# A change to a kernel

A Trainium2 kernel in Tile. Each change is traced through the code before it is run; then its result is given, and at the end why.

## The inputs

From the reference program:

~~~python
D_MODEL = 1024
BATCH = 1
SEQ = 512
DEPTH = 2
SSD_HEADS = 16
SSD_HEAD_DIM = 64
SSD_INNER = SSD_HEADS * SSD_HEAD_DIM
SSD_GROUPS = 2
SSD_STATE = 128
SSD_CONV = 4
SSD_CHUNK = 128
SSD_CONV_CH = SSD_INNER + 2 * SSD_GROUPS * SSD_STATE
SB_HEADS = 16
SB_HEAD_DIM = 64
SB_INNER = SB_HEADS * SB_HEAD_DIM
SB_BLOCK = 128
HY_SPLITS = [SSD_INNER, SSD_INNER + SSD_CONV_CH, SSD_INNER + SSD_CONV_CH + SSD_HEADS,
             SSD_INNER + SSD_CONV_CH + SSD_HEADS + SB_INNER,
             SSD_INNER + SSD_CONV_CH + SSD_HEADS + 2 * SB_INNER]
HY_IN_COLS = SSD_INNER + SSD_CONV_CH + SSD_HEADS + 3 * SB_INNER
HY_MIX = SSD_INNER + SB_INNER
ML_HEADS = 8
ML_QK_DIM = 64
ML_V_DIM = 128
ML_QK = ML_HEADS * ML_QK_DIM
ML_V = ML_HEADS * ML_V_DIM
ML_CHUNK = 128
ML_GATE_CAP = 15.0
ML_SPLITS = [ML_QK, 2 * ML_QK, 2 * ML_QK + ML_V, 2 * ML_QK + 2 * ML_V,
             2 * ML_QK + 2 * ML_V + ML_HEADS]
ML_IN_COLS = 2 * ML_QK + 2 * ML_V + 2 * ML_HEADS
D_FF = 2816
def setup_inputs(seed: int = 0) -> dict:
    key = jax.random.key(seed)
    ks = jax.random.split(key, 24)
    f32 = jnp.float32
    nrm = lambda kk, shape, s: jax.random.normal(kk, shape, f32) * s
    dt0 = jnp.exp(jax.random.uniform(ks[5], (N_EVEN, SSD_HEADS), f32, math.log(1e-3), math.log(1e-1)))
    return {
        "x": nrm(ks[0], (BATCH, SEQ, D_MODEL), 1.0),
        "norm_w": 1.0 + nrm(ks[1], (DEPTH, 2, D_MODEL), 0.02),
        "hy_in_w": nrm(ks[2], (N_EVEN, D_MODEL, HY_IN_COLS), D_MODEL ** -0.5),
        "ssd_conv_w": nrm(ks[3], (N_EVEN, SSD_CONV, SSD_CONV_CH), SSD_CONV ** -0.5),
        "ssd_conv_b": nrm(ks[4], (N_EVEN, SSD_CONV_CH), 0.02),
        "ssd_dt_bias": dt0 + jnp.log(-jnp.expm1(-dt0)),
        "ssd_a_log": jnp.log(jax.random.uniform(ks[6], (N_EVEN, SSD_HEADS), f32, 1.0, 16.0)),
        "ssd_d": 1.0 + nrm(ks[7], (N_EVEN, SSD_HEADS), 0.02),
        "ssd_norm_w": 1.0 + nrm(ks[8], (N_EVEN, SSD_INNER), 0.02),
        "sb_q_norm_w": 1.0 + nrm(ks[9], (N_EVEN, SB_HEAD_DIM), 0.02),
        "sb_k_norm_w": 1.0 + nrm(ks[10], (N_EVEN, SB_HEAD_DIM), 0.02),
        "hy_out_w": nrm(ks[11], (N_EVEN, HY_MIX, D_MODEL), HY_MIX ** -0.5),
        "ml_in_w": nrm(ks[12], (N_ODD, D_MODEL, ML_IN_COLS), D_MODEL ** -0.5),
        "ml_i_b": nrm(ks[13], (N_ODD, ML_HEADS), 0.01),
        "ml_f_b": jnp.linspace(3.0, 6.0, ML_HEADS, dtype=f32) + nrm(ks[14], (N_ODD, ML_HEADS), 0.02),
        "ml_norm_w": 1.0 + nrm(ks[15], (N_ODD, ML_V), 0.02),
        "ml_out_w": nrm(ks[16], (N_ODD, ML_V, D_MODEL), ML_V ** -0.5),
        "ffn_up_w": nrm(ks[17], (DEPTH, D_MODEL, 2 * D_FF), D_MODEL ** -0.5),
        "ffn_conv_w": nrm(ks[18], (DEPTH, FFN_CONV, 2 * D_FF), FFN_CONV ** -0.5),
        "ffn_conv_b": nrm(ks[19], (DEPTH, 2 * D_FF), 0.02),
        "ffn_down_w": nrm(ks[20], (DEPTH, D_FF, D_MODEL), D_FF ** -0.5),
    }
def setup_inputs(seed=0):
    import zlib
    import numpy as np
    out = dict(_drawn_inputs(seed))
    spreads = {}
    factors = {'ssd_conv_b': 2.804,
     'ssd_d': 6.142,
     'ssd_norm_w': 4.189,
     'sb_q_norm_w': 8.0,
     'sb_k_norm_w': 8.0,
     'ml_i_b': 8.0,
     'ml_norm_w': 7.594,
     'ffn_conv_b': 3.175}
    for name, (base, spread) in spreads.items():
        noise = np.random.default_rng([zlib.crc32(name.encode()), seed]).standard_normal(out[name].shape)
        drawn = base * np.exp(spread * noise) if base else spread * noise
        out[name] = __import__('jax').numpy.asarray(drawn.astype(out[name].dtype))
    for name, factor in factors.items():
        out[name] = (out[name] * factor).astype(out[name].dtype)
    return out
~~~

## The kernel

This version passes the check below. Parts that the changes do not touch are left out, as marked.

~~~python
import heapq
import math
import re
import numpy as np
import concourse.bass as bass
import concourse.tile as tile
from concourse import mybir
F32 = mybir.dt.float32
F32R = mybir.dt.float32r
AF = mybir.ActivationFunctionType
ALU = mybir.AluOpType
AX = mybir.AxisListType
PSUM = bass.MemoryType.PSUM
P = 128
T = 512
NB = 4
KD = 8
EPS = 1e-6
NEG = -1e30
FF = 22
DFF = 2816
def _feat(w):
    k, n = w.shape
    return list(w.reshape(k // P, P, n // P, P).transpose(2, 1, 0, 3))
def _tok(w):
    return list(w.reshape(4, 2, P, -1).transpose(0, 2, 1, 3))
# ... lines 27 to 61 left out
def _ffn_units(i, l):
    u = []
    up = _feat(i["ffn_up_w"][l])
    for j in range(FF):
        u += [up[j], up[FF + j]]
    dn = i["ffn_down_w"][l]
    parts = [_feat(dn[a:b]) for a, b in DOWN]
    for c in range(8):
        u += [p[c] for p in parts]
    return u
DOWN = [(0, 1024), (1024, 2048), (2048, 2816)]
X = lambda kind, *ns: [(kind, n) for n in ns]
# ... lines 74 to 88 left out
STEPS = {"ssd": 10, "att": 6, "kqv": 6}
L1_ORDER = [("k", 0), ("q", 0), ("k", 1), ("q", 1), ("v", 0), ("k", 2), ("q", 2), ("k", 3), ("q", 3), ("v", 1)] + [
    ("o", n) for n in range(8)]
def _consts():
    a = np.arange(P)
    ident = np.eye(P)
    tri = (a[:, None] <= a[None, :]).astype(float)
    ones = np.ones((P, P))
    mask_s = np.where(a[None, :] >= a[:, None], 0.0, NEG)
    mask_a = np.where(a[None, :] < a[:, None], 0.0, NEG)
    sel = np.zeros((P, 16))
    sel[a[:16], a[:16]] = 1.0
    sel[32 + a[:16], a[:16]] = 1.0
    scan = np.concatenate([np.zeros((P, 384)), (a[None, :] >= a[:, None]).astype(float)], axis=1)
    return np.concatenate([ident, tri, scan, ones, mask_s, sel, -sel], axis=1).astype(np.float32)
C_ID, C_TRI, C_SCAN, C_ONE, C_MS, C_SEL, C_NSEL, C_N = 0, 128, 256, 768, 896, 1024, 1040, 1056
def _params(i):
    cols, off = [], {}
    def add(name, a):
        off[name] = sum(c.shape[1] for c in cols)
        cols.append(a)
# ... lines 110 to 118 left out
    add("wq", col(np.tile(i["sb_q_norm_w"][0], 2)))
    add("wk", col(np.tile(i["sb_k_norm_w"][0], 2)))
# ... lines 121 to 128 left out
class View:
    def __init__(self, base, shape, chain=()):
        self.base, self.shape, self.chain = base, tuple(shape), chain
    def _then(self, shape, method, *args, **kw):
        return View(self.base, shape, self.chain + ((method, args, kw),))
    def __getitem__(self, idx):
        idx = idx if isinstance(idx, tuple) else (idx,)
        shape = []
        for i, d in enumerate(self.shape):
            if i >= len(idx):
                shape.append(d)
            elif isinstance(idx[i], slice):
                shape.append(len(range(*idx[i].indices(d))))
        return self._then(shape, "__getitem__", idx if len(idx) > 1 else idx[0])
    def rearrange(self, pattern, **sizes):
        side = lambda t: [x.strip("()").split() for x in re.findall(r"\([^)]*\)|\S+", t)]
        left, right = (side(t) for t in pattern.split("->"))
        known = dict(sizes)
        for names, d in zip(left, self.shape):
            have = math.prod(known[n] for n in names if n in known)
            for n in names:
                if n not in known:
                    known[n] = d // have
        return self._then([math.prod(known[n] for n in names) for names in right], "rearrange", pattern, **sizes)
    def bitcast(self, dt):
        return self._then(self.shape, "bitcast", dt)
    def unsqueeze(self, i):
        return self._then(self.shape[:i] + (1,) + self.shape[i:], "unsqueeze", i)
    def broadcast_to(self, shape):
        return self._then(shape, "broadcast_to", shape)
    def real(self):
        ap = self.base.real() if isinstance(self.base, VTile) else self.base
        for method, args, kw in self.chain:
            ap = getattr(ap, method)(*args, **kw)
        return ap
class VTile:
    def __init__(self, pool, shape, dt, tag, name, bufs):
        self.pool, self.shape, self.dt, self.tag, self.name, self.bufs = pool, shape, dt, tag, name, bufs
        self.psum = pool.space == PSUM
        self.made = None
    def real(self):
        if self.made is None:
            kw = {"tag": self.tag, "bufs": self.bufs} if self.tag else {}
            self.made = self.pool.real.tile(list(self.shape), self.dt, name=self.name, **kw)
        return self.made
class Pool:
    def __init__(self, real, bufs, space=None):
        self.real, self.bufs, self.space = real, bufs, space
    def tile(self, shape, dt, tag=None, name=None, bufs=None):
        t = VTile(self, tuple(shape), dt, tag, name, bufs or self.bufs)
        return View(t, shape)
# ... lines 180 to 182 left out
    def __init__(self, rec, name):
        self.rec, self.name = rec, name
    def __getattr__(self, method):
        return lambda *args, **kw: self.rec.add(self.name, method, args, kw)
LATENCY = {("scalar", "vector"): 131, ("vector", "scalar"): 128, ("vector", "vector"): 127, ("scalar", "scalar"): 140,
           ("scalar", "tensor"): 270, ("vector", "tensor"): 202, ("tensor", "scalar"): 197, ("tensor", "vector"): 197}
TABLES = {AF.Exp: 1, AF.Tanh: 1, AF.Sigmoid: 2, AF.Silu: 3}
class Recorder:
    def __init__(self):
        self.calls = []
        for e in ("tensor", "vector", "scalar", "gpsimd", "sync"):
            setattr(self, e, Engine(self, e))
    def add(self, engine, method, args, kw):
        c = Call()
        c.engine, c.method, c.args, c.kw, c.i = engine, method, args, kw, len(self.calls)
        views = [a for a in args if isinstance(a, View)] + [a for a in kw.values() if isinstance(a, View)]
        c.outs, c.ins = views[:1], views[1:]
        c.func = next((a for a in args if a in TABLES), None) if method == "activation" else None
        c.cost = self.cost(c)
        self.calls.append(c)
    @staticmethod
    def cost(c):
        out = c.outs[0]
        n = math.prod(out.shape[1:])
        psum = any(isinstance(v.base, VTile) and v.base.psum for v in c.ins)
        if c.engine == "tensor":
            m = c.ins[0].shape[-1]
            if c.method == "transpose":
                return max(109, 2.5 + n / 1.2)
            if c.ins[0].base.dt == F32R:
                return max(n / 2.4 + 2.5, m * 0.84)
            return max(4 * n / 2.4 + 5, 3.4 * m)
# ... lines 215 to 221 left out
        if c.engine == "scalar":
            ptr = sum(isinstance(c.kw.get(k), View) for k in ("bias", "scale"))
            return (52 if psum else 94) + 0.833 * n + 93.5 * ptr
        if c.engine == "sync":
            return math.prod(out.shape) * 4 / 360.0
        return 60 + 2.0 * n
    def order(self):
        calls = self.calls
        writer, readers, uses, first = {}, {}, {}, {}
        for c in calls:
            preds = {}
            for v in c.ins + c.outs:
                t = v.base
                if not isinstance(t, VTile):
                    continue
                first.setdefault(t, c)
                uses.setdefault(t, set()).add(c.i)
                if t in writer:
                    preds[writer[t]] = True
            ins = [v.base for v in c.ins if isinstance(v.base, VTile)]
            outs = [v.base for v in c.outs if isinstance(v.base, VTile)]
            for t in outs:
                for r in readers.get(t, ()):
                    preds.setdefault(r, False)
            for t in ins:
                readers.setdefault(t, []).append(c.i)
# ... lines 248 to 261 left out
        remaining = {t: len(u) for t, u in uses.items()}
        engines = ("tensor", "vector", "scalar", "gpsimd", "sync")
        free = dict.fromkeys(engines, 0.0)
        soon = {e: [] for e in engines}
        now = {e: [] for e in engines}
        table, done, result = None, {}, []
        def offer(c):
            for t in needs.get(c.i, ()):
                key = (t.pool, t.tag)
                f = freed.setdefault(key, [])
                k = turn[t] - t.bufs
                if k >= len(f):
                    waiting.setdefault((key, k), []).append(c)
                    return
                if k >= 0:
                    c.ready = max(c.ready, f[k] + 100)
            heapq.heappush(soon[c.engine], (c.ready, c.i))
# ... lines 279 to 281 left out
        while len(result) < len(calls):
# ... lines 283 to 296 left out
            if now[e]:
                i = now[e][0]
                if e == "scalar" and TABLES.get(calls[i].func, table) != table:
                    same = [j for j in now[e] if TABLES.get(calls[j].func, table) == table and j < i + SAME_TABLE]
                    i = min(same, default=i)
                now[e].remove(i)
                heapq.heapify(now[e])
# ... lines 304 to 316 left out
            for j in c.succs:
                d = calls[j]
                raw = d.preds[i]
                lag = LATENCY.get((e, d.engine), 150) if raw or e != d.engine else 0
                if e == d.engine == "tensor":
                    lag = 0
                d.ready = max(d.ready, end + lag)
                d.left -= 1
                if d.left == 0:
                    offer(d)
            for t in {v.base for v in c.ins + c.outs if isinstance(v.base, VTile) and v.base.tag}:
                remaining[t] -= 1
                if remaining[t] == 0:
# ... lines 330 to 336 left out
    def issue(self, nc):
        for i in self.order():
            c = self.calls[i]
            r = lambda a: a.real() if isinstance(a, View) else a
            getattr(getattr(nc, c.engine), c.method)(*(r(a) for a in c.args), **{k: r(v) for k, v in c.kw.items()})
SAME_TABLE = 60
W_BUFS = 5
RAW_BUFS = 2
SLOTS = 71
SLOT = 520
class Net:
    def __init__(self, tc, pools, xT, w, sizes, pp, off, cc, out, dbg=None):
# ... lines 349 to 358 left out
        c = self.const.tile([P, C_N], F32, name="cc")
        self.cc, self.cc_src = c, View(cc, cc.shape)
        self.pp = self.const.tile([P, pp.shape[1]], F32, name="pp")
        self.pp_src = View(pp, pp.shape)
        self.ccr = r = self.const.tile([P, 3 * P + 32], F32R, name="ccr")
        self.ident, self.tri, self.ones = c[:, 0:P], c[:, P : 2 * P], c[:, C_ONE : C_ONE + P]
        self.scan_mask = c[:, C_SCAN : C_SCAN + T]
        self.ident_r, self.ones_r, self.mask_s = r[:, 0:P], r[:, P : 2 * P], r[:, 2 * P : 3 * P]
        self.sel, self.nsel = r[:, 3 * P : 3 * P + 16], r[:, 3 * P + 16 : 3 * P + 32]
    def name(self, s):
        self.n += 1
        return f"{s}_{self.n}"
    def slot(self, s="s", dt=F32, n=T):
        return self.slots.tile([P, SLOT], dt, tag="slot", name=self.name(s))[:, 0:n]
    def sm(self, s="m", n=64, dt=F32, tag="sm", bufs=None):
        t = self.small.tile([P, 64], dt, tag=tag, name=self.name(s))
        return t[:, 0:n]
    def ps(self, tag="pj"):
        pool = "proj" if tag == "pj" else "work"
        return self.psp.tile([P, T], F32, tag=pool, name=self.name(tag))
    def param(self, name, n=0, w=1):
        o = self.off[name] + n
        return self.pp[:, o : o + w]
    def show(self, name, ap):
        if self.dbg is not None and name in self.dbg:
            d = self.dbg[name]
            self.nc.sync.dma_start(View(d, d.shape), ap)
    def prefetch(self, held=0):
        nc = self.nc
        while self.wi < len(self.sizes) and len(self.wq) + held < W_BUFS:
# ... lines 389 to 392 left out
            raw = self.wp.tile([P, 1024], F32, tag="raw", bufs=RAW_BUFS, name=self.name("raw"))[:, 0:n]
            nc.sync.dma_start(raw, src)
            if n == P:
                hl = self.wp.tile([P, KD, 32], F32R, tag="hl", bufs=1, name=self.name("hl"))
                rk = raw.rearrange("p (k c) -> p k c", k=KD)
                nc.scalar.copy(hl[:, :, 0:16], rk)
                nc.vector.tensor_tensor(hl[:, :, 16:32], rk, hl[:, :, 0:16].bitcast(F32), op=ALU.subtract)
                self.wq.append((hl, None))
                continue
            hi = self.wp.tile([P, 1024], F32R, tag="hi", bufs=W_BUFS, name=self.name("hi"))[:, 0:n]
            lo = self.wp.tile([P, 1024], F32R, tag="lo", bufs=W_BUFS, name=self.name("lo"))[:, 0:n]
            nc.scalar.copy(hi, raw)
            nc.vector.tensor_tensor(lo, raw, hi.bitcast(F32), op=ALU.subtract)
            self.wq.append((hi, lo))
    def unit(self, held=0):
        self.prefetch(held)
        u = self.wq.pop(0)
        self.prefetch(held + 1)
        return u
    def mm3(self, ps, a, b, start, stop):
        mm = self.nc.tensor.matmul
        mm(ps, a[0], b[0], start=start, stop=False)
        mm(ps, a[0], b[1], start=False, stop=False)
        mm(ps, a[1], b[0], start=False, stop=stop)
    def split(self, src, s="x", n=T):
        hi, lo = self.slot(s + "h", F32R, n), self.slot(s + "l", F32R, n)
        self.nc.scalar.copy(hi, src)
        self.nc.vector.tensor_tensor(lo, src, hi.bitcast(F32), op=ALU.subtract)
        return hi, lo
    def split_scaled(self, src, scale, s="x", n=T):
        hi, lo = self.slot(s + "h", F32R, n), self.slot(s + "l", F32R, n)
        self.nc.scalar.activation(hi, src, AF.Copy, scale=scale)
        self.nc.vector.scalar_tensor_tensor(lo, src, scale, hi.bitcast(F32), op0=ALU.mult, op1=ALU.subtract)
        return hi, lo
    def transpose(self, out, in_):
        k = in_.shape[0]
        self.nc.tensor.transpose(out, in_, self.ident[0:k, 0:k])
    def feat(self, ps, xs, u=None, start=True, stop=True):
        hi, lo = u or self.unit()
        k = hi.shape[-1] // P
        for j in range(k):
            c = slice(j * P, (j + 1) * P)
            self.mm3(ps, (hi[:, c], lo[:, c]), xs[j], start and j == 0, stop and j == k - 1)
    def tok_block(self, ps, xs, us, tb):
        t = slice(tb * P, (tb + 1) * P)
        n = us[0][0].shape[-1] // 2
        for k in range(KD):
            hi, lo = us[k // 2]
            c = slice((k % 2) * n, (k % 2 + 1) * n)
            self.mm3(ps[:, 0:n], (xs[k][0][:, t], xs[k][1][:, t]), (hi[:, c], lo[:, c]), k == 0, k == KD - 1)
    def rsqrt(self, y, x, n):
        v, I32 = self.nc.vector, mybir.dt.int32
        b, m = self.sm("nb", n), self.sm("nm", n)
        v.tensor_scalar(y.bitcast(I32), x.bitcast(I32), 1, None, op0=ALU.logical_shift_right)
        v.tensor_scalar(y.bitcast(I32), y.bitcast(I32), -1, 0x5F3759DF, op0=ALU.mult, op1=ALU.add)
        v.tensor_scalar(m, x, -0.5, None, op0=ALU.mult)
        for _ in range(3):
            v.tensor_tensor(b, y, y, op=ALU.mult)
            v.tensor_tensor(b, b, m, op=ALU.mult)
            v.scalar_tensor_tensor(y, b, 1.5, y, op0=ALU.add, op1=ALU.mult)
    def sumsq_add(self, acc, src, first):
        if first:
            self.nc.scalar.activation(acc, src, AF.Square)
            return
        sq = self.slot("sq")
        self.nc.scalar.activation(sq, src, AF.Square)
        self.nc.vector.tensor_tensor(acc, acc, sq, op=ALU.add)
    def rstd(self, acc, nfeat):
        nc = self.nc
        ps = self.ps("tt")
        parts = self.split(acc, "acc")
        for tb in range(NB):
            for j, p in enumerate(parts):
                nc.tensor.matmul(ps[:, 2 * tb : 2 * tb + 2], p[:, tb * P : (tb + 1) * P], self.ones_r[:, 0:2], start=j == 0, stop=j == 1)
        var, r = self.sm("var", 4, tag="keep"), self.sm("rstd", 4, tag="keep")
        nc.vector.tensor_scalar(var, ps[:, 0 : 2 * NB : 2], 1.0 / nfeat, EPS, op0=ALU.mult, op1=ALU.add)
        nc.gpsimd.tensor_tensor(r, var, self.mhalf[:, 0:NB], op=ALU.pow)
        dg = self.slot("dg")
        nc.vector.tensor_tensor(self.v3(dg, NB), self.ident.unsqueeze(1).broadcast_to([P, NB, P]),
                                r.unsqueeze(2).broadcast_to([P, NB, P]), op=ALU.mult)
        pb = self.ps("tt")
        for j, p in enumerate(self.split(dg, "dg")):
            nc.tensor.matmul(pb, self.ones_r, p, start=j == 0, stop=j == 1)
        rb = self.slot("rb")
        nc.scalar.copy(rb, pb)
        return var, r, rb
    def norm(self, h, wname):
        acc = self.slot("acc")
        xs = [self.split_scaled(h[k], self.param(wname, k), "xn") for k in range(KD)]
        for k in range(KD):
            self.sumsq_add(acc, h[k], k == 0)
        var, r, rb = self.rstd(acc, 1024)
        return xs, var, r, rb
    def log1pexp(self, dst, e, n):
        v = self.nc.vector
        t, s, q, a = (self.sm("l", n) for _ in range(4))
        v.tensor_scalar(t, e, 2.0, None, op0=ALU.add)
        v.reciprocal(t, t)
        v.tensor_tensor(s, e, t, op=ALU.mult)
        v.tensor_tensor(q, s, s, op=ALU.mult)
        v.tensor_scalar(a, q, 1.0 / 17, None, op0=ALU.mult)
        for k in (15, 13, 11, 9, 7, 5, 3):
            v.scalar_tensor_tensor(a, a, 1.0 / k, q, op0=ALU.add, op1=ALU.mult)
        v.scalar_tensor_tensor(a, a, 1.0, s, op0=ALU.add, op1=ALU.mult)
        v.tensor_scalar(dst, a, 2.0, None, op0=ALU.mult)
    def gate_proj(self, xs, rb):
        nc = self.nc
        hl, _ = self.unit()
        ps = self.ps()
        for k in range(KD):
            for j in range(2):
                nc.tensor.matmul(ps[0:32, :], hl[:, k, :], xs[k][j], start=(k == 0 and j == 0), stop=(k == KD - 1 and j == 1))
        g = self.slot("g")
        nc.vector.tensor_tensor(g[0:32, :], ps[0:32, :], rb[0:32, :], op=ALU.mult)
        pt = self.ps("tt")
        for tb in range(NB):
            self.transpose(pt[:, tb * 32 : tb * 32 + 32], g[0:32, tb * P : (tb + 1) * P])
        a = self.slot("ga")
        nc.scalar.copy(a[:, 0:P], pt[:, 0:P])
        a3 = a[:, 0:P].rearrange("p (b c) -> p b c", b=NB)
        r = self.sm("gp", 64)
        nc.vector.tensor_tensor(r.rearrange("p (b c) -> p b c", b=NB), a3[:, :, 0:16], a3[:, :, 16:32], op=ALU.add)
        return r
    def v3(self, ap, b):
        return ap.rearrange("p (b c) -> p b c", b=b)
    def ssd_gates(self, x):
        nc = self.nc
        e, ab, dt, da = self.sm("e"), self.sm("ab"), self.sm("dt", tag="keep"), self.sm("da", tag="keep")
        nc.vector.scalar_tensor_tensor(ab, x, -1.0, x, op0=ALU.mult, op1=ALU.max)
        nc.scalar.activation(e, ab, AF.Exp, scale=-1.0)
        self.log1pexp(dt, e, 64)
        nc.vector.scalar_tensor_tensor(dt, x, 0.0, dt, op0=ALU.max, op1=ALU.add)
        ea = self.sm("ea", 16)
        nc.scalar.activation(ea, self.param("rows", 16, 16), AF.Exp)
        nc.vector.scalar_tensor_tensor(self.v3(da, NB), self.v3(dt, NB), -1.0,
                                       ea.unsqueeze(1).broadcast_to([P, NB, 16]), op0=ALU.mult, op1=ALU.mult)
        ps = self.ps("tt")
        nc.tensor.matmul(ps[:, 0:64], self.tri, da, start=True, stop=True)
        nc.tensor.matmul(ps[:, 64:128], self.ones, da, start=True, stop=True)
        self.nacs, self.eacs, self.cd = (self.sm(s, tag="keep") for s in ("nacs", "eacs", "cd"))
        nc.vector.tensor_scalar(self.nacs, ps[:, 0:64], -1.0, None, op0=ALU.mult)
        nc.scalar.activation(self.eacs, ps[:, 0:64], AF.Exp)
        nc.scalar.activation(self.cd, ps[:, 64:128], AF.Exp)
        de = self.sm("de")
        nc.vector.tensor_tensor(de, ps[:, 64:128], self.nacs, op=ALU.add)
        nc.scalar.activation(de, de, AF.Exp)
        self.dt = dt
        self.dtd = self.sm("dtd", tag="keep")
        nc.vector.tensor_tensor(self.dtd, dt, de, op=ALU.mult)
        pf = self.ps("tt")
        for c in range(NB):
            nc.tensor.matmul(pf[0:16, c * P : (c + 1) * P], da[:, c * 16 : c * 16 + 16], self.tri, start=True, stop=True)
        self.acs = self.slot("acs", F32R)
        nc.gpsimd.memset(self.acs.bitcast(F32)[0:64, :], 0.0)
        nc.scalar.copy(self.acs[0:16, :], pf[0:16, :])
        nc.vector.tensor_tensor(self.acs[32:48, :], pf[0:16, :], self.acs[0:16, :].bitcast(F32), op=ALU.subtract)
    def xbc_tile(self, xs, rb, n):
        nc = self.nc
        ps = self.ps()
        self.feat(ps, xs)
        u, c = self.slot("u"), self.slot("c")
        nc.vector.tensor_tensor(u, ps, rb, op=ALU.mult)
        nc.scalar.activation(c, u, AF.Identity, scale=self.param("cw3", n), bias=self.param("cb", n))
        for d in (1, 2, 3):
            nc.vector.scalar_tensor_tensor(c[:, d:T], u[:, 0 : T - d], self.param(f"cw{3 - d}", n), c[:, d:T],
                                           op0=ALU.mult, op1=ALU.add)
        nc.scalar.activation(c, c, AF.Silu)
        return c
    def ssd_bc(self, b, c):
        nc = self.nc
        bs, cs = self.split(b, "b"), self.split(c, "c")
        pt = self.ps("tt")
        for k in range(3):
            self.transpose(pt[:, k * P : (k + 1) * P], b[:, k * P : (k + 1) * P])
        bt = self.split(pt[:, 0:384], "bt", 384)
        pc = self.ps("yy")
        for k in range(NB):
            s = slice(k * P, (k + 1) * P)
            self.mm3(pc[:, s], (bs[0][:, s], bs[1][:, s]), (cs[0][:, s], cs[1][:, s]), True, True)
        cb = self.slot("cb")
        nc.scalar.copy(cb, pc)
        return cs, bt, cb
    def ssd_quad(self, q, xs, cs, bt, cb):
        nc, v = self.nc, self.nc.vector
        def hs(ap, c0, n, h0, nh):
            return ap.rearrange("p (b c) -> p b c", b=NB)[:, c0 : c0 + n, h0 : h0 + nh].unsqueeze(3).broadcast_to([P, n, nh, 64])
        v4 = lambda ap, nh: ap.rearrange("p (b c d) -> p b c d", c=nh, d=64)
        h0 = 4 * q
        pick = lambda t, c: t[c // 2][:, (c % 2) * 256 : (c % 2) * 256 + 256]
        pick2 = lambda t, c: (pick([x[0] for x in t], c), pick([x[1] for x in t], c))
        xe, xd = [self.slot("xe"), self.slot("xe", n=256)], []
        for k in range(2):
            pt = self.ps("tt")
            for c in range(NB):
                self.transpose(pt[:, c * P : (c + 1) * P], xs[k][:, c * P : (c + 1) * P])
            b, h = self.slot("xd"), h0 + 2 * k
            for j, n in ((0, 2), (1, 1)):
                o = xe[j].rearrange("p (b c d) -> p b c d", c=4, d=64)[:, :, 2 * k : 2 * k + 2, :]
                v.tensor_tensor(o, v4(pt[:, j * 256 : j * 256 + n * P], 2), hs(self.dtd, 2 * j, n, h, 2), op=ALU.mult)
            v.tensor_tensor(v4(b, 2), v4(pt, 2), hs(self.dt, 0, 4, h, 2), op=ALU.mult)
            xd.append(b)
            yield
        xe = [self.split(xe[0], "xe"), self.split(xe[1], "xe", 256)]
        blk = lambda t, c: (t[0][:, c * P : (c + 1) * P], t[1][:, c * P : (c + 1) * P])
        ps = [self.ps("yy"), self.ps("yy")]
        for c in range(3):
            self.mm3(pick(ps, c), blk(bt, c), pick2(xe, c), True, True)
        st = [self.slot("st"), self.slot("st", n=256)]
        nc.scalar.copy(pick(st, 0), pick(ps, 0))
        for c in (1, 2):
            o = pick(st, c)
            v.tensor_tensor(v4(o, 4), v4(pick(st, c - 1), 4), hs(self.cd, c, 1, h0, 4), op=ALU.mult)
            v.tensor_tensor(o, pick(ps, c), o, op=ALU.add)
        ss = [self.split(st[0], "st"), self.split(st[1], "st", 256)]
        yield
        ps = [self.ps("yy"), self.ps("yy")]
        for c in range(3):
            self.mm3(pick(ps, c), blk(cs, c + 1), pick2(ss, c), True, True)
        yo = [self.slot("yo"), self.slot("yo", n=256)]
        for j, n in ((0, 2), (1, 1)):
            v.tensor_tensor(v4(yo[j], 4), v4(ps[j][:, 0 : n * 256], 4), hs(self.eacs, 2 * j + 1, n, h0, 4), op=ALU.mult)
        yield
        for k in range(2):
            x, d = xs[k], self.split(xd[k], "xd")
            y = self.slot("y")
            for e in range(2):
                h = h0 + 2 * k + e
                pe = self.ps("zz")
                nc.tensor.matmul(pe, self.sel[0:64, h : h + 1].broadcast_to([64, P]), self.acs[0:64, :], start=True, stop=False)
                nc.tensor.matmul(self.v3(pe, NB), self.ident_r, self.mask_s.unsqueeze(1).broadcast_to([P, NB, P]), start=False, stop=True)
                m = self.slot("E")
                for c in range(NB):
                    nc.scalar.activation(m[:, c * P : (c + 1) * P], pe[:, c * P : (c + 1) * P], AF.Exp,
                                         bias=self.nacs[:, c * 16 + h : c * 16 + h + 1])
                v.tensor_tensor(m, m, cb, op=ALU.mult)
                ms = self.split(m, "M")
                py = self.ps("yy")
                for c in range(NB):
                    f = slice(c * P + e * 64, c * P + e * 64 + 64)
                    self.mm3(py[0:64, c * P : (c + 1) * P], (d[0][:, f], d[1][:, f]), blk(ms, c), True, True)
                nc.scalar.copy(y[e * 64 : e * 64 + 64, :], py[0:64, :])
                yield
            pt = self.ps("tt")
            for c in range(3):
                self.transpose(pt[:, (c + 1) * P : (c + 2) * P], pick(yo, c)[:, k * P : (k + 1) * P])
            v.tensor_tensor(y[:, P:T], pt[:, P:T], y[:, P:T], op=ALU.add)
            v.scalar_tensor_tensor(x, x, self.param("D", 2 * q + k), y, op0=ALU.mult, op1=ALU.add)
            yield
    def z_tile(self, xs, rb, n, y, acc, first):
        nc = self.nc
        ps = self.ps()
        self.feat(ps, xs)
        z, s = self.slot("z"), self.slot("zs")
        nc.vector.tensor_tensor(z, ps, rb, op=ALU.mult)
        nc.scalar.activation(s, z, AF.Sigmoid)
        nc.vector.tensor_tensor(y, z, y, op=ALU.mult)
        nc.vector.tensor_tensor(y, y, s, op=ALU.mult)
        self.sumsq_add(acc, y, first)
    def kqv(self, xs, ev, r, pr, dt=None):
        nc, v = self.nc, self.nc.vector
        us = [self.unit(held=j) for j in range(4)]
        st = [self.slot("kqs"), self.slot("kqs")]
        vh, vl = self.slot("Vh", F32R), self.slot("Vl", F32R)
        raw = [self.slot("Vr"), self.slot("Vr")] if dt is not None else None
        for tb in range(NB):
# ... lines 658 to 662 left out
            if raw:
# ... lines 664 to 666 left out
                v.scalar_tensor_tensor(dt[:, tb * 16 : tb * 16 + 16], both[:, P : P + 16], rt, self.param("rows", 0, 16), op0=ALU.mult, op1=ALU.add)
            nc.scalar.activation(vh[:, b], src, AF.Copy, scale=rt)
            v.scalar_tensor_tensor(vl[:, b], src, rt, vh[:, b].bitcast(F32), op0=ALU.mult, op1=ALU.subtract)
            yield
        ss, f = self.sm("ss", 16), self.sm("f", 16)
        for j in range(2):
            sq = self.slot("sq")
            nc.scalar.activation(sq, st[j], AF.Square)
            v.tensor_reduce(ss[:, 8 * j : 8 * j + 8], self.v3(sq, 8), axis=AX.X, op=ALU.add)
        v.scalar_tensor_tensor(self.v3(ss, NB), self.v3(ss, NB), 1.0 / 64, ev.unsqueeze(2).broadcast_to([P, NB, 4]),
                               op0=ALU.mult, op1=ALU.add)
        self.rsqrt(f, ss, 16)
        for j in range(2):
            v.tensor_tensor(self.v3(st[j], 8), self.v3(st[j], 8), f[:, 8 * j : 8 * j + 8].unsqueeze(2).broadcast_to([P, 8, 64]), op=ALU.mult)
        yield
        pk, pq = self.ps("tt"), self.ps("tt")
# ... lines 683 to 687 left out
        for e in range(2):
# ... lines 689 to 691 left out
            nc.scalar.copy(kh[other], pk[own])
            v.tensor_tensor(kl[own], pk[own], kh[own].bitcast(F32), op=ALU.subtract)
            nc.scalar.activation(q[own], pq[own], AF.Copy, scale=self.wqk[own])
            v.scalar_tensor_tensor(q[other], pq[own], self.wqk[own], q[own].bitcast(F32), op0=ALU.mult, op1=ALU.subtract)
            K.append(kh)
            Q.append(q)
        self.kqv_of[pr] = (K, kl, Q, (vh, vl))
        yield
    def sb_pair(self, pr):
# ... lines 701 to 704 left out
        for e in range(2):
            rows = slice(e * 64, e * 64 + 64)
            py = self.ps("yy")
            for seg in ((0, 1), (2,), (3,)):
                pz = self.ps("zz")
                n, spans = 0, []
                for tb in seg:
# ... lines 712 to 714 left out
                    t = slice(tb * P, (tb + 1) * P)
                    nc.tensor.matmul(o, Q[e][:, t], K[e][:, 0:w], start=True, stop=False)
                    nc.tensor.matmul(o, Q[e][rows, t], kl[rows, 0:w], start=False, stop=True)
                    n += w
                gt, wt = self.slot("gt"), self.slot("wt")
                nc.scalar.activation(gt[:, 0:n], pz[:, 0:n], AF.Sigmoid, scale=-1.0)
                nc.scalar.activation(wt[:, 0:n], pz[:, 0:n], AF.Sigmoid)
                for tb, a, w in spans:
                    b = a + w
                    d = wt[:, b - P : b]
                    nc.gpsimd.affine_select(d, in_=d, compare_op=ALU.is_gt, fill=0.0, base=0, pattern=[[-1, P]], channel_multiplier=1)
                    rev, one = gt[:, a + 1 : b][:, ::-1], self.scan_mask[:, T - w + 1 : T][:, ::-1]
                    nc.vector.tensor_tensor_scan(rev, rev, one, 1.0, op0=ALU.mult, op1=ALU.max)
# ... lines 728 to 740 left out
    def ml_gates(self, xs, rb):
        nc, v = self.nc, self.nc.vector
        x = self.gate_proj(xs, rb)
        x3 = self.v3(x, NB)
        v.tensor_tensor(x3, x3, self.param("rows", 32, 16).unsqueeze(1).broadcast_to([P, NB, 16]), op=ALU.add)
        nc.scalar.activation(x, x, AF.Tanh, scale=1.0 / 15.0)
        v.tensor_scalar(x, x, 15.0, None, op0=ALU.mult)
        k3 = lambda t: t.rearrange("p (b c) -> p b c", b=NB)
        fc, ab, e, lf = (self.sm(s, 32) for s in ("fc", "ab", "e", "lf"))
        v.tensor_scalar(k3(fc), x3[:, :, 8:16], 0.0, None, op0=ALU.min)
        v.scalar_tensor_tensor(k3(ab), x3[:, :, 8:16], -1.0, x3[:, :, 8:16], op0=ALU.mult, op1=ALU.max)
        nc.scalar.activation(e, ab, AF.Exp, scale=-1.0)
        self.log1pexp(lf, e, 32)
        v.tensor_tensor(lf, fc, lf, op=ALU.subtract)
        ps = self.ps("tt")
        nc.tensor.matmul(ps[:, 0:32], self.tri, lf, start=True, stop=True)
        for c in range(NB):
            nc.tensor.matmul(ps[0:8, 32 + c : 33 + c], lf[:, c * 8 : c * 8 + 8], self.ones[:, 0:1], start=True, stop=True)
        b, g = self.sm("b", 32), self.sm("g", 4)
        v.tensor_copy(b, ps[:, 0:32])
        v.tensor_copy(g[0:8, :], ps[0:8, 32:36])
        d = self.sm("d", 32, tag="keep")
        v.tensor_tensor(k3(d), x3[:, :, 0:8], k3(b), op=ALU.subtract)
        pd = self.ps("tt")
        for c in range(NB):
            self.transpose(pd[0:8, c * P : (c + 1) * P], d[:, c * 8 : c * 8 + 8])
        M, mp = self.slot("M"), self.sm("mp", 8)
        dT = self.slot("dT")
        nc.scalar.copy(dT[0:8, :], pd[0:8, :])
        v.memset(mp[0:8, 0:1], 0.0)
        for c in range(NB):
            s = slice(c * P, (c + 1) * P)
            v.tensor_tensor_scan(M[0:8, s], dT[0:8, s], dT[0:8, s], mp[0:8, c : c + 1], op0=ALU.max, op1=ALU.max)
            v.tensor_copy(mp[0:8, 4 + c : 5 + c], M[0:8, c * P + P - 1 : c * P + P])
            if c < 3:
                v.tensor_tensor(mp[0:8, c + 1 : c + 2], g[0:8, c : c + 1], mp[0:8, 4 + c : 5 + c], op=ALU.add)
        self.mhl = self.slot("mhl", F32R)
        nc.gpsimd.memset(self.mhl.bitcast(F32)[0:64, :], 0.0)
        nc.scalar.copy(self.mhl[0:8, :], M[0:8, :])
        v.tensor_tensor(self.mhl[32:40, :], M[0:8, :], self.mhl[0:8, :].bitcast(F32), op=ALU.subtract)
        dg = self.sm("dg", 64)
        v.tensor_tensor(dg[0:8, :].rearrange("p (b c) -> p b c", b=8), self.ident[0:8, 0:8].unsqueeze(1).broadcast_to([8, 8, 8]),
                        mp[0:8, 0:8].unsqueeze(2).broadcast_to([8, 8, 8]), op=ALU.mult)
        pm = self.ps("tt")
        for c in range(NB):
            self.transpose(pm[:, c * 8 : c * 8 + 8], M[0:8, c * P : (c + 1) * P])
        nc.tensor.matmul(pm[:, 64:128], self.ones[0:8, :], dg[0:8, :], start=True, stop=True)
        mb = self.sm("mb", 64)
        v.tensor_copy(mb, pm[:, 64:128])
        self.wint, self.emt, self.eend, self.aold = (self.sm(s, 32, tag="keep") for s in ("wint", "emt", "eend", "aold"))
        v.tensor_tensor(self.wint, mb[:, 0:32], pm[:, 0:32], op=ALU.subtract)
        v.tensor_tensor(self.emt, b, pm[:, 0:32], op=ALU.add)
        v.tensor_tensor(self.eend, d, mb[:, 32:64], op=ALU.subtract)
        v.tensor_tensor(self.aold, mb[:, 0:32], mb[:, 32:64], op=ALU.subtract)
        for t, s in ((self.wint, 1.0), (self.emt, -1.0), (self.eend, 1.0), (self.aold, 1.0)):
            nc.scalar.activation(t, t, AF.Exp, scale=s)
        self.d = d
    def ml_k(self, xs, rb, n):
        ps = self.ps()
        self.feat(ps, xs)
        k = self.slot("k")
        self.nc.vector.tensor_tensor(k, ps, rb, op=ALU.mult)
        self.mk[n] = (k, self.split(k, "k"))
    def ml_q(self, xs, rb, n):
        ps = self.ps()
        self.feat(ps, xs)
        q = self.slot("q")
        self.nc.vector.scalar_tensor_tensor(q, ps, 0.125, rb, op0=ALU.mult, op1=ALU.mult)
        self.mq[n] = self.split(q, "q")
    def ml_v(self, xs, r, half):
        nc = self.nc
        us = [self.unit(held=j) for j in range(4)]
        self.mv[half] = []
        for tb in range(NB):
            ps = self.ps()
            self.tok_block(ps, xs, us, tb)
            hi, lo = self.slot("vh", F32R, SLOT), self.slot("vl", F32R, SLOT)
            h3, l3, p3 = self.v3(hi, 4), self.v3(lo, 4), self.v3(ps, 4)
            rt = r[:, tb : tb + 1]
            nc.gpsimd.memset(h3[:, :, 128:129].bitcast(F32), 1.0)
            nc.gpsimd.memset(h3[:, :, 129:130].bitcast(F32), 0.0)
            nc.gpsimd.memset(l3[:, :, 128:130].bitcast(F32), 0.0)
            nc.scalar.activation(h3[:, :, 0:128], p3, AF.Copy, scale=rt)
            nc.vector.scalar_tensor_tensor(l3[:, :, 0:128], p3, rt, h3[:, :, 0:128].bitcast(F32), op0=ALU.mult, op1=ALU.subtract)
            self.mv[half].append((h3, l3))
            yield
    def ml_core(self, half):
        nc, v = self.nc, self.nc.vector
        V = self.mv[half]
        hc = lambda ap, c, n=4: ap[:, c * 8 + half * 4 : c * 8 + half * 4 + n]
        sws = []
        for hh in range(4):
            h = half * 4 + hh
            pr, rows = h // 2, slice((h % 2) * 64, (h % 2) * 64 + 64)
            (_, kk), qq = self.mk[pr], self.mq[pr]
            pe = self.ps("zz")
            nc.tensor.matmul(pe, self.nsel[0:64, h : h + 1].broadcast_to([64, P]), self.mhl[0:64, :], start=True, stop=False)
            nc.tensor.matmul(self.v3(pe, NB), self.ident_r, self.mask_s.unsqueeze(1).broadcast_to([P, NB, P]), start=False, stop=True)
            E = self.slot("E")
            for c in range(NB):
                nc.scalar.activation(E[:, c * P : (c + 1) * P], pe[:, c * P : (c + 1) * P], AF.Exp,
                                     bias=self.d[:, c * 8 + h : c * 8 + h + 1])
            px = self.ps("yy")
            for c in range(NB):
                s = slice(c * P, (c + 1) * P)
                self.mm3(px[:, s], (kk[0][rows, s], kk[1][rows, s]), (qq[0][rows, s], qq[1][rows, s]), True, True)
            v.tensor_tensor(E, px, E, op=ALU.mult)
            sws.append(self.split(E, "sw"))
            yield
        kws = []
        for c in range(3):
            pt = self.ps("tt")
            for k in range(2):
                self.transpose(pt[:, k * P : (k + 1) * P], self.mk[half * 2 + k][0][:, c * P : (c + 1) * P])
            a = self.slot("kw", n=256)
            v.tensor_tensor(self.v3(a, 4), self.v3(pt[:, 0:256], 4), hc(self.eend, c).unsqueeze(2).broadcast_to([P, 4, 64]), op=ALU.mult)
            kws.append(self.split(a, "kw", 256))
        yield
        C, Cs = None, None
        outs = []
        for c in range(NB):
            s = slice(c * P, (c + 1) * P)
            num = self.slot("num", n=SLOT)
            n3 = self.v3(num, 4)
            for par in range(2):
                heads = (par, par + 2)
                pi = self.ps("yy")
                for j, hh in enumerate(heads):
                    self.mm3(pi[:, j * 130 : j * 130 + 130], (sws[hh][0][:, s], sws[hh][1][:, s]), (V[c][0][:, hh], V[c][1][:, hh]), True, True)
                nc.scalar.copy(n3[:, par::2, :], self.v3(pi[:, 0:260], 2))
                if c > 0:
                    po = self.ps("zz")
                    rows = slice(par * 64, par * 64 + 64)
                    for j, hh in enumerate(heads):
                        qq = self.mq[half * 2 + j]
                        self.mm3(po[:, j * 130 : j * 130 + 130], (qq[0][rows, s], qq[1][rows, s]),
                                 (Cs[0][rows, j * 130 : j * 130 + 130], Cs[1][rows, j * 130 : j * 130 + 130]), True, True)
                    for j, hh in enumerate(heads):
                        v.scalar_tensor_tensor(n3[:, hh, :], po[:, j * 130 : j * 130 + 130], hc(self.wint, c)[:, hh : hh + 1],
                                               n3[:, hh, :], op0=ALU.mult, op1=ALU.add)
            if c < 3:
                new = self.slot("C", n=260)
                for j in range(2):
                    pst = self.ps("yy")
                    vv = lambda x: x[:, 2 * j : 2 * j + 2, :].rearrange("p a b -> p (a b)")
                    kc = slice(j * P, (j + 1) * P)
                    self.mm3(pst[:, 0:260], (kws[c][0][:, kc], kws[c][1][:, kc]), (vv(V[c][0]), vv(V[c][1])), True, True)
                    for par in range(2):
                        rows = slice(par * 64, par * 64 + 64)
# ... lines 890 to 896 left out
                C = new
                Cs = self.split(C, "C", 260)
            r, ss, f = self.sm("r", 4), self.sm("ss", 4), self.sm("f", 4)
            v.scalar_tensor_tensor(r, n3[:, :, 128], -1.0, n3[:, :, 128], op0=ALU.mult, op1=ALU.max)
            v.tensor_tensor(r, r, hc(self.emt, c), op=ALU.max)
            v.reciprocal(r, r)
            sq = self.slot("sq")
            nc.scalar.activation(self.v3(sq, 4), n3[:, :, 0:128], AF.Square)
            v.tensor_reduce(ss, self.v3(sq, 4), axis=AX.X, op=ALU.add)
            v.tensor_tensor(ss, ss, r, op=ALU.mult)
            v.tensor_tensor(ss, ss, r, op=ALU.mult)
            v.tensor_scalar(ss, ss, 1.0 / 128, EPS, op0=ALU.mult, op1=ALU.add)
            nc.gpsimd.tensor_tensor(f, ss, self.mhalf[:, 0:4], op=ALU.pow)
            v.tensor_tensor(f, f, r, op=ALU.mult)
            hm = self.slot("hm")
            v.tensor_tensor(self.v3(hm, 4), n3[:, :, 0:128], f.unsqueeze(2).broadcast_to([P, 4, P]), op=ALU.mult)
            outs.append(hm)
            yield
        self.hm[half] = outs
    def ml_o(self, xs, rb, n):
        nc = self.nc
        ps = self.ps()
        self.feat(ps, xs)
        o = self.slot("o")
        nc.vector.tensor_tensor(o, ps, rb, op=ALU.mult)
        nc.scalar.activation(o, o, AF.Sigmoid)
        self.so[n] = o
    def ml_y(self, h):
        nc = self.nc
        half, hh = h // 4, h % 4
        pt = self.ps("tt")
        for c in range(NB):
            self.transpose(pt[:, c * P : (c + 1) * P], self.hm[half][c][:, hh * P : (hh + 1) * P])
        y = self.so[h]
        nc.vector.scalar_tensor_tensor(y, pt, self.param("mn", h), y, op0=ALU.mult, op1=ALU.mult)
        return self.split(y, "my")
    def ffn(self, l, h, last):
# ... lines 934 to 936 left out
        for j in range(FF):
            cc = []
            for part in range(2):
# ... lines 940 to 943 left out
                nc.vector.tensor_tensor(u, ps, rb, op=ALU.mult)
                nc.scalar.activation(c, u, AF.Identity, scale=self.param(f"fw{l}2", n), bias=self.param(f"fb{l}", n))
                for d in (1, 2):
                    nc.vector.scalar_tensor_tensor(c[:, d:T], u[:, 0 : T - d], self.param(f"fw{l}{2 - d}", n), c[:, d:T],
# ... lines 948 to 962 left out
    def load_x(self, a=0, b=KD):
        h = []
        for k in range(a, b):
            t = self.slot("h")
            self.nc.sync.dma_start(t, self.xT[k])
            h.append(t)
        return h
    def run(self):
        nc = self.nc
        self.mhalf = self.const.tile([P, 8], F32, name="mhalf")
# ... lines 973 to 980 left out
        self.wqk = self.const.tile([P, 1], F32, name="wqk")
        nc.vector.scalar_tensor_tensor(self.wqk, self.param("wq"), 0.125, self.param("wk"), op0=ALU.mult, op1=ALU.mult)
        xs, var, r, rb = self.norm(h, "nw00")
        del h
        ev = self.sm("ev", 4, tag="keep")
        nc.vector.tensor_scalar(ev, var, EPS, None, op0=ALU.mult)
        self.kqv_of, self.ysb = {}, {}
        xt, S = {}, {}
        def item(kind, n):
# ... lines 990 to 994 left out
            elif kind == "kqv":
                dt = self.sm("dtx") if n == 0 else None
                for k, _ in enumerate(self.kqv(xs, ev, r, n, dt)):
                    if n == 0 and k == NB - 1:
# ... lines 999 to 1021 left out
        def items(xs):
            for x in xs:
                yield from item(*x)
# ... lines 1025 to 1036 left out
        S.clear()
        self.ffn(0, h, False)
        for c in range(8):
            self.show(f"h2{c}", h[c])
# ... lines 1041 to 1060 left out
        for c in range(8):
# ... lines 1062 to 1064 left out
            self.show(f"h3{c}", h[c])
        self.ffn(1, h, True)
def drain(g):
    for _ in g:
        pass
def weave(a, na, b, nb):
    ia = ib = 0
    while a is not None or b is not None:
        if a is not None and (b is None or ia * nb <= ib * na):
            ia += 1
            if next(a, "end") == "end":
                a = None
        else:
            ib += 1
            if next(b, "end") == "end":
                b = None
def build(tc, xT, w, sizes, pp, off, cc, out, dbg=None):
    with tc.tile_pool(name="const", bufs=1) as const, tc.tile_pool(name="wp", bufs=1) as wp, \
            tc.tile_pool(name="slots", bufs=SLOTS) as slots, tc.tile_pool(name="small", bufs=12) as small, \
            tc.tile_pool(name="psp", bufs=4, space=PSUM) as psp:
        pools = Pool(const, 1), Pool(wp, 1), Pool(slots, SLOTS), Pool(small, 12), Pool(psp, 4, PSUM)
        net = Net(tc, pools, xT, w, sizes, pp, off, cc, out, dbg)
        net.run()
        with tc.manual_schedule():
            net.nc.issue(tc.nc)
        return net.nc
def prepare(inputs):
    i = {k: np.asarray(v) for k, v in inputs.items()}
    units = _units(i)
    sizes = [u.size // P for u in units]
    w = np.concatenate([u.reshape(-1) for u in units])
    pp, off = _params(i)
    xT = np.ascontiguousarray(i["x"][0].T).reshape(KD, P, T)
    return {"xT": xT, "w": w, "pp": pp, "cc": _consts()}, sizes, off
def kernel(**inputs):
    import concourse.bacc as bacc
    from concourse.bass_utils import run_bass_kernel_spmd
    arrays, sizes, off = prepare(inputs)
    nc = bacc.Bacc("TRN2", target_bir_lowering=False, num_devices=1)
    aps = {k: nc.dram_tensor(f"in_{k}", a.shape, F32, kind="ExternalInput").ap() for k, a in arrays.items()}
    out = nc.dram_tensor("out_h", (KD, P, T), F32, kind="ExternalOutput").ap()
    with tile.TileContext(nc) as tc:
        build(tc, aps["xT"], aps["w"], sizes, aps["pp"], off, aps["cc"], out)
    res = run_bass_kernel_spmd(nc, [{f"in_{k}": a for k, a in arrays.items()}], core_ids=[0])
    got = np.asarray(res.results[0]["out_h"])
    return np.ascontiguousarray(got.reshape(KD * P, T).T)[None]
~~~

## The check

Each version is built for the chip and then run in the instruction-level simulator with its race detector on. The run must end, and the outputs must be finite and agree with the reference within bounds. A version can fail by a data race, a semaphore race, a deadlock, NaN or inf, wrong values, a read of memory that it has not written, or a refusal by the build. The simulator fills memory that was never written with NaN and refuses most reads of bytes that still belong to an earlier tile. Tile gives a tile its slot at its first write; tiles of one tag take their slots in the order in which the code first writes them, while other ready work may be reordered; a deadlock over slots is found when the kernel is built.

## Change 1, to the kernel above

~~~diff
--- before.py
+++ after.py
@@ -515,6 +515,9 @@
         return r
     def v3(self, ap, b):
         return ap.rearrange("p (b c) -> p b c", b=b)
+    def keep_causal(self, a):
+        a3 = self.v3(a, NB)
+        self.nc.gpsimd.affine_select(a3, in_=a3, compare_op=ALU.is_ge, fill=0.0, base=0, pattern=[[0, NB], [1, P]], channel_multiplier=-1)
     def ssd_gates(self, x):
         nc = self.nc
         e, ab, dt, da = self.sm("e"), self.sm("ab"), self.sm("dt", tag="keep"), self.sm("da", tag="keep")
@@ -571,6 +574,7 @@
             self.mm3(pc[:, s], (bs[0][:, s], bs[1][:, s]), (cs[0][:, s], cs[1][:, s]), True, True)
         cb = self.slot("cb")
         nc.scalar.copy(cb, pc)
+        self.keep_causal(cb)
         return cs, bt, cb
     def ssd_quad(self, q, xs, cs, bt, cb):
         nc, v = self.nc, self.nc.vector
@@ -618,13 +622,12 @@
             for e in range(2):
                 h = h0 + 2 * k + e
                 pe = self.ps("zz")
-                nc.tensor.matmul(pe, self.sel[0:64, h : h + 1].broadcast_to([64, P]), self.acs[0:64, :], start=True, stop=False)
-                nc.tensor.matmul(self.v3(pe, NB), self.ident_r, self.mask_s.unsqueeze(1).broadcast_to([P, NB, P]), start=False, stop=True)
+                nc.tensor.matmul(pe, self.sel[0:64, h : h + 1].broadcast_to([64, P]), self.acs[0:64, :], start=True, stop=True)
                 m = self.slot("E")
                 for c in range(NB):
                     nc.scalar.activation(m[:, c * P : (c + 1) * P], pe[:, c * P : (c + 1) * P], AF.Exp,
                                          bias=self.nacs[:, c * 16 + h : c * 16 + h + 1])
-                v.tensor_tensor(m, m, cb, op=ALU.mult)
+                v.scalar_tensor_tensor(m, m, 3e38, cb, op0=ALU.min, op1=ALU.mult)
                 ms = self.split(m, "M")
                 py = self.ps("yy")
                 for c in range(NB):
@@ -834,12 +837,12 @@
             pr, rows = h // 2, slice((h % 2) * 64, (h % 2) * 64 + 64)
             (_, kk), qq = self.mk[pr], self.mq[pr]
             pe = self.ps("zz")
-            nc.tensor.matmul(pe, self.nsel[0:64, h : h + 1].broadcast_to([64, P]), self.mhl[0:64, :], start=True, stop=False)
-            nc.tensor.matmul(self.v3(pe, NB), self.ident_r, self.mask_s.unsqueeze(1).broadcast_to([P, NB, P]), start=False, stop=True)
+            nc.tensor.matmul(pe, self.nsel[0:64, h : h + 1].broadcast_to([64, P]), self.mhl[0:64, :], start=True, stop=True)
             E = self.slot("E")
             for c in range(NB):
                 nc.scalar.activation(E[:, c * P : (c + 1) * P], pe[:, c * P : (c + 1) * P], AF.Exp,
                                      bias=self.d[:, c * 8 + h : c * 8 + h + 1])
+            self.keep_causal(E)
             px = self.ps("yy")
             for c in range(NB):
                 s = slice(c * P, (c + 1) * P)
~~~

### Trace

**Step 1. The hunks.**
- Hunk 1 adds `keep_causal(a)`: one in-place GpSimd `affine_select` on a [128, 4, 128] view. No new tile or tag.
- Hunk 2 calls it on `cb` (tag "slot", SBUF) after `nc.scalar.copy(cb, pc)`.
- Hunk 3 makes the SSD `pe` group a single matmul, `start=True, stop=True`, dropping the `mask_s` matmul. The multiply by `cb` becomes `v.scalar_tensor_tensor(m, m, 3e38, cb, op0=ALU.min, op1=ALU.mult)`.
- Hunk 4 does the same to the `pe` of `ml_core`, then calls `keep_causal(E)` after the exponentials and before the product with `px`.

**Step 2. Which elements does the select keep?**
`pattern=[[0, NB], [1, P]]`, `base=0`, `channel_multiplier=-1`, `compare_op=ALU.is_ge` give the value j - p for column j of any block, kept where it is not negative. Partition 0 keeps all 128 columns of each block; partition 64 keeps columns 64 to 127; partition 127 keeps only column 127. The removed mask was `np.where(a[None, :] >= a[:, None], 0.0, NEG)`, zero for column >= partition. The two regions are equal, diagonal included.

The sign convention is tested by the existing call in `sb_pair`: `is_gt`, `pattern=[[-1, P]]`, `channel_multiplier=1` keeps p - j > 0, which agrees with `mask_a` (`a[None, :] < a[:, None]`). The reading is consistent.

**Step 3. Shape and operand legality.**
`cb` and `E` come from `self.slot`, which returns `[:, 0:512]` of a 520-column tile. `v3(a, 4)` gives [128, 4, 128], one pattern entry per free dimension. Both operands are SBUF float32; the Trainium skill's PSUM page forbids GpSimd any PSUM operand, and none is present: the PSUM tiles are `pc` and `pe`, not `cb` and `E`. In the recorder the positional view becomes the output and `in_=a3` an input, and `issue` resolves keyword views too, so dependencies on the base tile are recorded.

**Step 4. Is the layout of `cb` the one the mask needs?**
`self.mm3(pc[:, s], (bs...), (cs...), True, True)` has B as the stationary operand, so the output partition is the source position and the column is the target position. `pe` has `acs` along columns and `nacs` as the per-partition bias, the same layout. Every chunk c = 0, 1, 3 lies in its own 128-column block, so the repeated zero-step block pattern fits. `cb` is masked once and read by each head's `scalar_tensor_tensor`; the printed lines show no reader wanting the unmasked half. The call storing it lies in left-out lines of `run`.

**Step 5. Can the PSUM group be left open or stale?**
Each `pe` is [128, 512] float32, exactly one 2 KiB bank. The single matmul writes all 512 columns and 128 partitions with `start=True`, so nothing earlier is accumulated. The stationary operand is `sel[0:64, h]` broadcast to [64, 128]; the moving operand is `acs[0:64, :]`, memset over those rows and then filled at 0:16 and 32:48. `mhl` is memset over the same rows and filled at 0:8 and 32:40. No unwritten row is read. `ident_r` and `mask_s` merely lose these readers.

**Step 6. What does the unmasked SSD exponential hold?**
`da` is -dt times exp(a_log), so `acs` falls along a chunk. For t < s, `acs[t] - acs[s]` is positive. With A up to 16 and dt near 0.1 to 0.16 on average, 127 steps can give roughly 200 to 300, above the float32 exponential limit near 88. Infinity in `m` is therefore likely for some heads.

Does infinity times a zeroed `cb` make NaN? The order in the instruction decides: `op0=ALU.min` with 3e38 first, so infinity becomes 3e38, a finite float32; then `op1=ALU.mult` with `cb` = 0.0 gives 0. NaN does not follow, since both exponent terms are finite: `acs` is a finite sum, and its hi and lo parts are finite.

For kept elements the exponent is at most about zero, so the clamp changes nothing. The diagonal stays near exp(0) = 1. `split(m)` then sees finite values only.

The remaining exposure is whether an intermediate infinity in `m` is itself rejected. The stated check asks for finite outputs; the clamp keeps the infinity inside one tile, which is overwritten in place before any other reader.

**Step 7. The ML exponential.**
`E` is exp(d[s] - M[t]), with M the running maximum. For t < s the value may be positive, by the growth of `d` over a chunk. `d` is the input gate minus the cumulated log forget gate; with forget biases 3 to 6 the mean step is below about 0.1, so about 10 over a chunk, plus a few units from the input gate. The exponential stays far below overflow. Here the zeroing is a selection rather than a product, so even an infinity would be replaced. The later `v.tensor_tensor(E, px, E, op=ALU.mult)` gets exact zeros where column < partition, as exp(-1e30) gave before.

**Step 8. Ordering of the new GpSimd accesses.**
`keep_causal(E)` follows four ScalarE writes and precedes the VectorE product; all name the base tile `E`. `keep_causal(cb)` follows the ScalarE copy and precedes the VectorE readers. Tile adds semaphores across engines from these accesses. GpSimd neighbours are memsets, `affine_select` and `pow` calls on other tiles; the skill warns about a Pool instruction reading partitions another core wrote just before, but this select is elementwise within a partition.

Shared-port contention with VectorE costs time only.

**Step 9. Slots and deadlock.**
No tile is added and no first write is reordered in the recorded program: `cb`, `m`, `E` and `pe` have the same first writers. The select only extends a lifetime already covered by the next reader. The slot demand in order of first writes is unchanged, though `order`, partly left out, may place ready work differently.

**Step 10. Weighing.**
No race, stale read or illegal operand was found. The riskiest access is the read of `m` holding infinity below the diagonal (column < partition); it is closed by `op0=ALU.min` with 3e38 ahead of the multiply by the zeros written by `keep_causal(cb)`. The residual risk is an objection to infinity on the way, then a scheduling surprise. The forecast is that the version will pass.

Verdict before the run: it passes the check (chance of passing: 71 in 100).

### Result

The version produced NaN or inf.

~~~text
NonfiniteError: dt.float32@zz_200_916_set+384:[[512, 128], [1, 128]]_acted has 1 nonfinite elements, 0.006103515625%
~~~

## Trying a fix

Step 6 foresaw this infinity and left its rejection open. `zz_200_916` at `+384` is very likely the SSD `pe`, block c = 3; one of 128 x 128 activated values is 0.0061 percent. The sum must be bounded before `AF.Exp`; the `3e38` clamp follows it. Step 7 keeps ML finite.

~~~diff
--- before.py
+++ after.py
@@ -626,7 +626,8 @@
                 m = self.slot("E")
                 for c in range(NB):
-                    nc.scalar.activation(m[:, c * P : (c + 1) * P], pe[:, c * P : (c + 1) * P], AF.Exp,
-                                         bias=self.nacs[:, c * 16 + h : c * 16 + h + 1])
-                v.scalar_tensor_tensor(m, m, 3e38, cb, op0=ALU.min, op1=ALU.mult)
+                    v.tensor_scalar(m[:, c * P : (c + 1) * P], pe[:, c * P : (c + 1) * P],
+                                    self.nacs[:, c * 16 + h : c * 16 + h + 1], 0.0, op0=ALU.add, op1=ALU.min)
+                nc.scalar.activation(m, m, AF.Exp)
+                v.tensor_tensor(m, m, cb, op=ALU.mult)
                 ms = self.split(m, "M")
                 py = self.ps("yy")
~~~

The sum `pe` plus `nacs` is cut at 0.0 before `AF.Exp`, so every result lies between 0 and 1. Kept exponents are at most zero but for rounding, so their values hold, and `cb` still zeroes the rest. No tile is added. The risks are a `tensor_scalar` with a pointer scalar beside an immediate, the changed schedule that follows from moving the first write of `m` to VectorE, and an ML exponent larger than estimated; all look small. Chance of passing: 87 in 100.

The patched version passed the check.

The run confirms that bounding `pe` plus `nacs` before `AF.Exp` is enough for the check; the patched version was not run on a chip. It cures the overflow and keeps the mask matmuls out. It gives up the bias fused into the ScalarE exponentials, which becomes four VectorE instructions, and the `3e38` clamp. "Step 7 keeps ML finite" rests on an estimate: `ml_core` has no clamp before its exponentials, and this run merely met no infinity there.

## Why change 1 failed

The rule comes from the check, which fails a version by NaN or inf, and from the message: an infinity that an activation writes on the way counts. Before the change, the `mask_s` matmul added -1e30 ahead of the exponential, giving 0. On a chip (not run) the code makes the infinity harmless: the min leaves at most 3e38, and the zero in `cb` makes it 0. Only the checker is shown to object.

The trace in hindsight. Step 6 went wrong. It derived that "Infinity in `m` is therefore likely for some heads", then let the clamp close it: "The stated check asks for finite outputs; the clamp keeps the infinity inside one tile". That narrowed the check, whose list fails a version by "NaN or inf" and does not limit that to the outputs. The step did name the rejection of an intermediate infinity as the remaining exposure, but Step 10 called the access closed by `op0=ALU.min` and ranked a likely event as residual risk.

The estimate of 200 to 300 is neither confirmed nor refuted: the message shows one element over the limit in one block. The patched version passed with the mLSTM side unchanged, so its exponentials raised no infinity in that run, which fits Step 7's estimate without proving it as a bound. Its remark that "even an infinity would be replaced" makes Step 6's mistake again: under this check an infinity written to `E` would fail before the select runs. The reasoning that NaN does not follow was sound but answered another question. Step 4 lists the chunks as c = 0, 1, 3 and leaves out 2; the loop covers all four, so its conclusion stands.

To carry over. When an additive mask ahead of an exponential is replaced by zeroing after it, show or enforce a bound on the exponent in the discarded half as well: under a check that rejects infinities on the way, a clamp in the following instruction comes too late.
